# A change to a kernel

A Trainium2 kernel in raw Bass. Each change is traced through the code before it is run; then its result is given, and at the end why.

## The inputs

From the reference program:

~~~python
D_MODEL = 1024
BATCH = 1
SEQ = 256
DEPTH = 1
DEC_BATCH = 1
DEC_SEQ = 64
PAST_LEN = 128
CHUNK = 64
SSM_HEADS = 16
SSM_HEAD_DIM = 64
D_SSM = SSM_HEADS * SSM_HEAD_DIM
SSM_GROUPS = 2
D_STATE = 128
CONV_W = 4
D_CONV = D_SSM + 2 * SSM_GROUPS * D_STATE
SSD_CHUNK = CHUNK
ATT_HEADS = 8
ATT_HEAD_DIM = 64
D_ATT = ATT_HEADS * ATT_HEAD_DIM
LEFT_CHUNKS = 8
ATT_LEFT = LEFT_CHUNKS * CHUNK
BAND = ATT_LEFT + CHUNK
REL_CLIP = 128
ATT_SCALE = ATT_HEAD_DIM ** -0.5
D_MIX = D_SSM + D_ATT
D_IN_PROJ = D_SSM + D_CONV + SSM_HEADS + 3 * D_ATT
N_EXPERTS = 32
TOP_K = 4
D_FF = D_MODEL
SWIGLU_ALPHA = 1.702
SWIGLU_LIMIT = 7.0
MOE_BLOCK = 128
EPS = 1e-5
kernel_name = "hybrid_ssd_chunkattn_moe_stream_step"
_drawn_inputs = setup_inputs
def setup_inputs(seed: int = 0) -> dict:
    key = jax.random.key(seed)
    ks = jax.random.split(key, 25)
    f32 = jnp.float32
    nrm = lambda k, shape, s: jax.random.normal(k, shape, f32) * s
    att_rows = min(ATT_LEFT, PAST_LEN)
    dt0 = jnp.exp(jax.random.uniform(ks[10], (DEPTH, SSM_HEADS), f32, math.log(1e-3), math.log(1e-1)))
    return {
        'x_prompt': nrm(ks[0], (BATCH, SEQ, D_MODEL), 1.0),
        'x_sample': nrm(ks[1], (DEC_BATCH, DEC_SEQ, D_MODEL), 1.0),
        'cache_k': nrm(ks[2], (DEPTH, DEC_BATCH, att_rows, ATT_HEADS, ATT_HEAD_DIM), 1.0),
        'cache_v': nrm(ks[3], (DEPTH, DEC_BATCH, att_rows, ATT_HEADS, ATT_HEAD_DIM), 1.0),
        'state_conv': nrm(ks[4], (DEPTH, DEC_BATCH, CONV_W - 1, D_CONV), 1.0),
        'state_ssm': nrm(ks[5], (DEPTH, DEC_BATCH, SSM_HEADS, SSM_HEAD_DIM, D_STATE), 0.1),
        'norm_mix_g': 1.0 + nrm(ks[6], (DEPTH, D_MODEL), 0.02),
        'w_in': nrm(ks[7], (DEPTH, D_MODEL, D_IN_PROJ), D_MODEL ** -0.5),
        'conv_w': nrm(ks[8], (DEPTH, CONV_W, D_CONV), CONV_W ** -0.5),
        'conv_b': nrm(ks[9], (DEPTH, D_CONV), 0.02),
        'dt_bias': dt0 + jnp.log(-jnp.expm1(-dt0)),
        'a_log': jnp.log(jax.random.uniform(ks[11], (DEPTH, SSM_HEADS), f32, 1.0, 16.0)),
        'd_skip': 1.0 + nrm(ks[12], (DEPTH, SSM_HEADS), 0.1),
        'ssm_norm_g': 1.0 + nrm(ks[13], (DEPTH, D_SSM), 0.02),
        'att_norm_g': 1.0 + nrm(ks[14], (DEPTH, D_ATT), 0.02),
        'rel_bias_table': nrm(ks[15], (DEPTH, ATT_HEADS, 2 * REL_CLIP + 1), 0.1),
        'w_out': nrm(ks[16], (DEPTH, D_MIX, D_MODEL), D_MIX ** -0.5),
        'norm_ffn_g': 1.0 + nrm(ks[17], (DEPTH, D_MODEL), 0.02),
        'w_router': nrm(ks[18], (DEPTH, D_MODEL, N_EXPERTS), D_MODEL ** -0.5),
        'b_router': nrm(ks[19], (DEPTH, N_EXPERTS), 0.01),
        'w_gate_up': nrm(ks[20], (DEPTH, N_EXPERTS, D_MODEL, 2 * D_FF), D_MODEL ** -0.5),
        'b_gate_up': nrm(ks[21], (DEPTH, N_EXPERTS, 2 * D_FF), 0.02),
        'w_down': nrm(ks[22], (DEPTH, N_EXPERTS, D_FF, D_MODEL), D_FF ** -0.5),
        'b_down': nrm(ks[23], (DEPTH, N_EXPERTS, D_MODEL), 0.02),
        'norm_final_g': 1.0 + nrm(ks[24], (D_MODEL,), 0.02),
    }
def setup_inputs(seed=0):
    import zlib
    import numpy as np
    out = dict(_drawn_inputs(seed))
    spreads = {}
    factors = {'b_gate_up': 6.84, 'b_down': 7.736, 'norm_final_g': 2.837}
    for name, (base, spread) in spreads.items():
        noise = np.random.default_rng([zlib.crc32(name.encode()), seed]).standard_normal(out[name].shape)
        drawn = base * np.exp(spread * noise) if base else spread * noise
        out[name] = jnp.asarray(drawn.astype(out[name].dtype))
    for name, factor in factors.items():
        out[name] = (out[name] * factor).astype(out[name].dtype)
    return out
~~~

## The kernel

This version passes the check below. Parts that the changes do not touch are left out, as marked.

~~~python
import numpy as np
import concourse.bass as bass
from concourse import mybir
from contextlib import ExitStack
D = 1024
SP, SS = 256, 64
HEADS, P_HEAD, NSTATE, GROUPS = 16, 64, 128, 2
D_SSM = HEADS * P_HEAD
D_CONV = D_SSM + 2 * GROUPS * NSTATE
TAPS = 4
AH, AD = 8, 64
D_ATT = AH * AD
# ... lines 13 to 33 left out
HALF = 512
# ... lines 35 to 39 left out
GU_CHUNKS, DN_CHUNKS = 4, 2
# ... lines 41 to 44 left out
MAX_BLOCKS = NE + TC * TOPK // CAP
# ... lines 46 to 50 left out
def build(nc, x_prompt, x_sample, cache_k, cache_v, state_conv, state_ssm,
# ... lines 52 to 62 left out
    with ctx:
# ... lines 64 to 81 left out
        before = sb("before", [1, NE], i32)
# ... lines 83 to 155 left out
        xe = view(r6, 0, HALF)
# ... lines 157 to 228 left out
        names = """mix_in vectors_mm ident_ready x_turned rstd_mm raw_ev consts gain_in head_in late_in eps_ready par_ready cvhist_in ext_out bias_in sraw_in gfin_in ssq
# ... lines 230 to 233 left out
            sqrt3 rstd_ready xn_ready hf_mm hf_dve hf_act lgp_mm pl_ready lgt_mm chosen_ready chosen01_ready rexp pv_ready pos_mm first_ready zeros_ready route_ready p_ready xe_mm ct_mm xe_ev
            xt_mm xt_ev gu_mm gate_mm gs_used gs_used1 gs_used2 ds_used g_ready sig_ready glu_ready up_ready act_ready
            comb_mm o_ev c_ready at_mm at_ev d_mm yy_ready turns_ready turns_mm order_ready bej_ready bej_mm b_hi brow_ready yyl_ready sel_ready rows_in up_in
# ... lines 237 to 244 left out
        def bank(b, rows=128):
            return PS[0:rows, b, :]
# ... lines 247 to 255 left out
        def _(sp):
# ... lines 257 to 286 left out
            def load_expert(e, c):
                if c < GU_CHUNKS:
                    w, h, k0, k = w_gate_up[0], c // 2, 2 * (c % 2), 2
                else:
                    w, h, k0, k = w_down[0], c - GU_CHUNKS, 0, 4
                rows = w[bass.ds(e, 1)].rearrange("a (h p k) n -> p (a h) k n", h=2, p=128)
                if c == GU_CHUNKS - 1:
# ... lines 294 to 298 left out
            for c in range(GU_CHUNKS + DN_CHUNKS):
# ... lines 300 to 312 left out
            with sp.Fori(1, NE) as n:
                e = sp.value_load(order[0:1, bass.ds(n, 1)], min_val=0, max_val=NE - 1)
                first = sp.value_load(before[0:1, bass.ds(n, 1)], min_val=1, max_val=MAX_BLOCKS)
                for c in range(GU_CHUNKS + DN_CHUNKS):
                    sp.wait_ge(s[used[c]], first)
# ... lines 318 to 429 left out
        def _(act):
# ... lines 431 to 463 left out
            def copy_rows(dst, t, cols, b, func=ACT.Copy):
# ... lines 465 to 472 left out
            for c in range(4, CT):
                act.wait_ge(s["proj_mm"], c + 1)
                a.activation(pad[:, c, 3:3 + HC], PS[:, c % 4, 0:HC], ACT.Copy).then_inc(s["proj_ev"], 1)
# ... lines 476 to 493 left out
            def feature_out(c):
                a.activation(qk[:, c, :], PS[:, lane(), 0:HC], ACT.Copy).then_inc(s["lane_ev"], 1)
            def values_out(t):
                copy_rows(vt, t, slice(0, 512), lane()).then_inc(s["lane_ev"], 1)
            def keys_out(t):
                act.wait_ge(s["key_mm"], t + 1)
                a.activation(kt[0:ROWS[t], t, :], PS[0:ROWS[t], key_bank(t), :], ACT.Copy).then_inc(s["key_ev"], 1)
# ... lines 501 to 508 left out
            def state_rows(n, q, b):
                return a.activation(s_out[n][:, 4 * q:4 * q + 4, :], bank(b).rearrange("p (k n) -> p k n", k=4), ACT.Copy)
# ... lines 511 to 578 left out
            norm_ssd(2)
            for q in range(2):
                act.wait_ge(s["hst_mm"], q + 1)
                state_rows(1, q, 4 + q).then_inc(s["hst_ev"], 1)
            exponents(0)
            act.wait_ge(s["rec2"], 1)
            for q in range(2):
                a.activation(z[0:SS, 2, 512 * q:512 * q + 512], z[0:SS, 2, 512 * q:512 * q + 512], ACT.Identity,
                             scale=stat[0:SS, 18 + q:19 + q]).then_inc(s["mixn"], 1)
            exponents(1)
            act.wait_ge(s["cso_out"], 2 * 16)
            act.wait_ge(s["turn_mm"], 1)
            for k in range(8):
                last = mixed(2, k, 6, 64 * k)
            last.then_inc(s["mixS_ready"], 1)
            act.wait_ge(s["rows_in"], 3 * 16)
            a.activation(b_gu3[:, 0:D], b_gu[:, 0, :], ACT.Copy).then_inc(s["b_hi"], 1)
            exponents(2)
            act.wait_ge(s["up_in"], 7 * 16)
            a.activation(yy2[:, 0, :], b_dn, ACT.Copy).then_inc(s["b_hi"], 1)
            a.activation(b_gu3[:, D:2 * D], b_gu[:, 1, :], ACT.Copy).then_inc(s["b_hi"], 1)
            norm_att(0)
            exponents(3)
            act.wait_ge(s["sout_out"], 16)
            attended_out(0)
            exponents(4)
            norm_att(1)
            attended_out(1)
            exponents(5)
            act.wait_ge(s["vt_out"], NT * 16)
            def mean_square(t):
                rows = ROWS[t]
                act.wait_ge(s["out_ev"], (12, 14, OUT_PARTS)[t])
                step(a.activation(squares[0:rows], x[0:rows, t, :], ACT.Square, accum_out=stat[0:rows, t:t + 1]))
                a.activation(stat[0:rows, 3 + t:4 + t], stat[0:rows, t:t + 1], ACT.Sqrt,
                             scale=1.0 / D, bias=stat[0:rows, 10:11]).then_inc(s["sqrt3"], 1)
            def high_parts(t):
                act.wait_ge(s["xn_ready"], t + 1)
                a.activation(xb[t][0:ROWS[t], 0, :], xn[0:ROWS[t], t, :], ACT.Copy).then_inc(s["hi_ready"], 1)
            def middle_parts(t):
                act.wait_ge(s["rest_ready"], t + 1)
                a.activation(middle_part(t), remainder(t), ACT.Copy).then_inc(s["mid_ready"], 1)
            def normalised_rows(t):
                rows = ROWS[t]
                act.wait_ge(s["rstd_ready"], t + 1)
                a.activation(xn[0:rows, t, :], x[0:rows, t, :], ACT.Identity, scale=stat[0:rows, 6 + t:7 + t])\
                    .then_inc(s["xn_ready"], 1)
            def half_turned(t):
                rows = ROWS[t]
                act.wait_ge(s["hf_mm"], 2 * t + 2)
                a.activation(hfT[t][:, 4:8, :], PS[:, hf_banks(t)[1], :].rearrange("p (k n) -> p k n", k=4)[:, :, 0:rows],
                             ACT.Copy).then_inc(s["hf_act"], 1)
            mean_square(0)
            half_turned(0)
            norm_att(2)
            normalised_rows(0)
            mean_square(1)
            half_turned(1)
            normalised_rows(1)
            mean_square(2)
            normalised_rows(2)
            for t in range(NT):
                keys_out(t)
            for t in range(NT):
                high_parts(t)
            act.wait_ge(s["rexp"], 1)
            a.activation(expo[:, :, :], expo[:, :, :], ACT.Exp).then_inc(s["pv_ready"], 1)
            for free in ("at_ev", "yy_ready"):
                act.sem_inc(s[free], 1)
            act.wait_ge(s["xe_mm"], 1)
            a.activation(xe, bank(3), ACT.Copy).then_inc(s["xe_ev"], 1)
            act.wait_ge(s["gates_mm"], 1)
            a.activation(place[:, 0:256], PS[:, 4, 0:256], ACT.Copy)
            for h in range(2):
# ... lines 653 to 661 stand in the diff
                    a.activation(sg[:, part], ug[:, part], ACT.Sigmoid, scale=ALPHA).then_inc(s["sig_ready"], 1)
                act.wait_ge(s["ct_mm"], b + 1)
                act.wait_ge(s["comb_mm"], 5 * b + 5)
                a.activation(place[:, :], PS[:, 5, 0:128 * NT], ACT.Copy).then_inc(s["c_ready"], 1)
                if isinstance(b, int):
# ... lines 667 to 675 stand in the diff
            total = act.value_load(blocks[0:1, 0:1], min_val=NE, max_val=MAX_BLOCKS)
            with act.Fori(1, total) as b:
                expert_pass(b)
            a.activation(stat[:, 11:12], stat[:, 10:11], ACT.Sqrt)
            for t in range(2):
                act.wait_ge(s["o_ev"], 5 * total + 2 * t + 4)
                step(a.activation(r6[:, 0:D], x[:, t, :], ACT.Square, accum_out=stat[:, t:t + 1]))
                a.activation(stat[:, 3 + t:4 + t], stat[:, t:t + 1], ACT.Sqrt,
                             scale=1.0 / D, bias=stat[:, 10:11]).then_inc(s["sqrt4"], 1)
            act.wait_ge(s["o_ev"], 5 * total + 7)
            step(a.activation(r6[:, 0:HALF], x[:, 2, 0:HALF], ACT.Square, accum_out=stat[:, 2:3]))
            for h in range(2):
                other = slice(64 - 64 * h, 128 - 64 * h)
                last = a.activation(stat[64 * h:64 * h + 64, 12:13], stat[other, 2:3], ACT.Identity,
                                    scale=1.0 / D, bias=stat[other, 10:11])
            step(last)
            a.activation(stat[:, 5:6], stat[:, 2:3], ACT.Sqrt, scale=1.0 / D, bias=stat[:, 12:13]).then_inc(s["sqrt4"], 1)
        @block.vector
        def _(dve):
            v = nc.vector
            vc = [0]
            def step(ins):
                vc[0] += 1
                ins.then_inc(s["vchain"], 1)
                dve.wait_ge(s["vchain"], vc[0])
            step(v.memset(stat[:, :], 1.0))
            v.memset(stat[:, 10:11], EPS).then_inc(s["eps_ready"], 1)
            def raw_turned(h, t):
                rows = ROWS[t]
                dve.wait_ge(s["x_turned"], NT * h + t + 1)
                v.tensor_tensor(hT_raw[:, 4 * h:4 * h + 4, HCOL[t]:HCOL[t] + rows],
                                PS[:, turned_bank(h, t), :].rearrange("p (k n) -> p k n", k=4)[:, :, 0:rows],
                                bc(gmix[:, 4 * h:4 * h + 4].unsqueeze(2), 128, 4, rows), ALU.mult)\
                    .then_inc(s["hT_ready"], 1)
            def row_factor(t):
                rows = ROWS[t]
                dve.wait_ge(s["ssq"], t + 1)
                step(v.reciprocal(stat[0:rows, 6 + t:7 + t], stat[0:rows, 3 + t:4 + t]))
                v.tensor_scalar(diag[0:rows, t, :], ident[0:rows, :], stat[0:rows, 6 + t:7 + t], None, ALU.mult)\
                    .then_inc(s["hT_ready"], 1)
            def raw_features(c):
                dve.wait_ge(s["proj_mm"], c + 1)
                v.tensor_tensor(pad[:, c, 3:3 + HC], PS[:, c, 0:HC], rstd_cols, ALU.mult).then_inc(s["raw_ev"], 1)
            def normalised(h):
                v.tensor_tensor(hT[:, 4 * h:4 * h + 4, :], hT_raw[:, 4 * h:4 * h + 4, :],
                                bc(rstd_cols.unsqueeze(1), 128, 4, HC), ALU.mult).then_inc(s["hT_ready"], 1)
            dve.wait_ge(s["vectors_mm"], 1)
            step(v.tensor_copy(par[:, 0:8], PS[:, 6, 0:8]))
            for h in range(2):
                for t in range(NT):
                    raw_turned(h, t)
            for t in range(NT):
                row_factor(t)
            dve.wait_ge(s["consts"], 1)
            step(v.memset(rstd_cols[:, 256:259], 0.0))
            dve.wait_ge(s["rstd_mm"], 1)
            step(v.tensor_copy(rstd_cols[:, 0:256], PS[:, 5, 0:256]))
            step(v.tensor_copy(rstd_cols[:, 259:HC], PS[:, 5, 259:HC]))
            raw_features(0)
            normalised(0)
            raw_features(1)
            normalised(1)
            raw_features(2)
            raw_features(3)
            dve.wait_ge(s["head_in"], N_HEAD * 16)
            v.tensor_copy(ext[:, 0:256], tab[:, 1:NREL])
            v.tensor_copy(ext[:, 256:383], bc(tab[:, 2 * CLIP:NREL], AH, 127)).then_inc(s["ext_out"], 1)
            dve.wait_ge(s["vectors_mm"], 2)
            v.tensor_copy(par[:, 8:88], PS[:, 7, 8:88]).then_inc(s["par_ready"], 1)
            dve.wait_ge(s["par_ready"], 1)
            dve.wait_ge(s["vectors_mm"], 3)
            v.tensor_copy(prevT[:, :, :], PS[:, 6, 0:36].rearrange("p (k n) -> p k n", n=3)).then_inc(s["hist_ev"], 1)
            dve.wait_ge(s["hist_ev"], 1)
            for c in range(CT):
# ... lines 750 to 765 left out
            v.tensor_copy(ckT[:, :, :], bank(7).rearrange("p (k n) -> p k n", k=4)).then_inc(s["ck_ready"], 1)
            for q in range(2):
                dve.wait_ge(s["sraw_mm"], q + 1)
                v.tensor_copy(hst_s[:, 512 * q:512 * q + 512], bank(5 + q)).then_inc(s["sraw_ev"], 1)
# ... lines 770 to 841 left out
            def add_part(t, h, b, scale):
                if t < 2:
                    xx = x[:, t, 512 * h:512 * h + 512]
                    last = v.scalar_tensor_tensor(xx, bank(b), scale, xx, ALU.mult, ALU.add)
# ... lines 846 to 1052 left out
            def gathered(b):
                dve.wait_ge(s["xt_mm"], b + 1)
                v.tensor_tensor(xt, bank(3).rearrange("p (c h n) -> p c h n", c=4, h=2),
                                bc(gffn4[:, :, :].rearrange("p h c -> p c h").unsqueeze(3), 128, 4, 2, CAP),
                                ALU.mult).then_inc(s["xt_ev"], 1)
            def accumulate(n, i, banks):
# ... lines 1059 to 1061 left out
                v.scalar_tensor_tensor(xx, bank(banks[i]), gprev[:, t:t + 1], xx, ALU.mult, ALU.add).then_inc(s["o_ev"], 1)
# ... lines 1063 to 1084 left out
            step(v.tensor_scalar(few, key, own_key[:, 0:1], None, ALU.is_lt))
            step(v.tensor_reduce(turn_no, few, axis=X, op=ALU.add))
            step(v.tensor_scalar(at_turn[0:NE, 0, :], iota[0:NE, 0:NE + 1], turn_no[0:NE], own_key[0:NE, 1:2],
                                 ALU.is_equal, ALU.mult))
            v.tensor_scalar(at_turn[0:NE, 1, :], iota[0:NE, 0:NE + 1], turn_no[0:NE], pidx[0:NE],
                            ALU.is_equal, ALU.mult).then_inc(s["turns_ready"], 1)
            gathered(0)
            dve.wait_ge(s["turns_mm"], 1)
            step(v.tensor_copy(by_turn, PS[:, 2, 64:66 + 2 * NE].rearrange("p (a e) -> p a e", a=2)))
            step(v.tensor_tensor_scan(upto, by_turn[:, 0, 0:NE], zeros32, 0.0, ALU.add, ALU.add))
            step(v.tensor_tensor(few[0:1], upto[0:1], by_turn[0:1, 0, 0:NE], ALU.subtract))
            step(v.tensor_copy(before[:, :], few[0:1]))
            step(v.tensor_copy(order[:, :], by_turn[0:1, 1, 0:NE]))
            dve.sem_inc(s["order_ready"], 1)
            step(v.tensor_tensor(few, by_turn[:, 1, 1:NE + 1], by_turn[:, 1, 0:NE], ALU.subtract))
            step(v.tensor_scalar(done[:, 0, :], upto, pidx[:, 0:1], None, ALU.is_le))
            step(v.tensor_tensor(done[:, 1, :], done[:, 0, :], by_turn[:, 0, 0:NE], ALU.mult))
            step(v.tensor_tensor(done[:, 2, :], done[:, 0, :], few, ALU.mult))
            step(v.tensor_reduce(bej[:, :], done, axis=X, op=ALU.add))
            v.tensor_tensor(bej[:, 1:2], pidx[:, :], bej[:, 1:2], ALU.subtract).then_inc(s["bej_ready"], 1)
            one_hots(0)
            step(v.tensor_copy(blocks[:, :], upto[0:1, NE - 1:NE]))
            dve.wait_ge(s["pv_ready"], 1)
            step(v.tensor_tensor(expo[:, :, :], expo[:, :, :], chosen[:, :, :], ALU.mult))
            step(v.tensor_reduce(ps4[:, :], expo[:, :, :], axis=X, op=ALU.add))
            step(v.reciprocal(ps4[:, :], ps4[:, :]))
            dve.wait_ge(s["kt_out"], NT * 16)
            v.tensor_tensor(gates4, bc(expo[:, :, :].unsqueeze(2), 128, NT, 4, NE),
                            bc(ps4[:, :].unsqueeze(2).unsqueeze(3), 128, NT, 4, NE), ALU.mult).then_inc(s["gates_ready"], 1)
            dve.wait_ge(s["bej_mm"], 1)
            step(v.tensor_scalar(turn_of[:, :], PS[0:1, 3, 0:128], float(NE - 1), None, ALU.min))
            step(v.tensor_scalar(place_of[:, :], PS[0:1, 3, 128:256], 0.0, None, ALU.max))
            v.tensor_copy(expert_of[:, :], PS[0:1, 3, 256:384]).then_inc(s["route_ready"], 1)
            dve.wait_ge(s["gates_ready"], 1)
            step(v.tensor_copy(pg[:, :, NT:2 * NT].rearrange("p e t -> p t e"), gates4[:, :, 0, :]))
            step(v.tensor_copy(pg[SS:128, :, 2 * NT - 1:2 * NT].rearrange("p e t -> p t e"), gates4[0:SS, 2:3, 0, :]))
            dve.wait_ge(s["route_ready"], 1)
            dve.sem_inc(s["o_ev"], 2)
            dve.wait_ge(s["c_ready"], 1)
            for low in (NE, 3 * NE):
                step(v.tensor_tensor(place[low:low + NE, 0:256], PS[low:low + NE, 4, 0:256],
                                     place[low:low + NE, 0:256].bitcast(f32), ALU.subtract))
                own_cols = slice(256, TC) if low == NE else slice(TC, 384)
                v.tensor_tensor(place[low:low + NE, own_cols], PS[low:low + NE, 4, 256:TC],
                                place[low:low + NE, own_cols].bitcast(f32), ALU.subtract).then_inc(s["gates_held"], 1)
            dve.wait_ge(s["gates_held"], 2)
            dve.sem_inc(s["yyl_ready"], 1)
            def expert_pass(b, e, first=False):
                e_next = dve.value_load(expert_of[0:1, bass.ds(b + 1, 1)], min_val=0, max_val=NE - 1)
                j_next = dve.value_load(place_of[0:1, bass.ds(b + 1, 1)], min_val=0, max_val=TC // CAP - 1)
                if first:
                    positions_of(1, e_next)
                    first_one_hots(j_next)
                dve.wait_ge(s["gates_held"], b + 2)
                dve.wait_ge(s["ct_mm"], b + 1)
                if not first:
                    positions_of(b + 1, e_next)
                one_hots(j_next)
                dve.wait_ge(s["gs_used"], b + 1)
                selector(e_next)
                dve.wait_ge(s["gate_mm"], b + 1)
                for q in range(2):
                    part = slice(256 * q, 256 * q + 256)
                    v.tensor_scalar(ug[:, part], bank(0)[:, part], LIMIT, None, ALU.min).then_inc(s["g_ready"], 1)
                for q in range(2):
                    part = slice(256 * q, 256 * q + 256)
                    dve.wait_ge(s["sig_ready"], 2 * b + q + 1)
                    dve.wait_ge(s["g_ready"], 2 * b + 2)
                    v.tensor_tensor(sg[:, part], sg[:, part], ug[:, part], ALU.mult).then_inc(s["glu_ready"], 1)
                dve.wait_ge(s["gu_mm"], b + 1)
                v.tensor_scalar(uu, bank(1), LIMIT, -LIMIT, ALU.min, ALU.max).then_inc(s["up_ready"], 1)
                dve.wait_ge(s["glu_ready"], 2 * b + 2)
                dve.wait_ge(s["up_ready"], b + 1)
                v.scalar_tensor_tensor(ac, uu, 1.0, sg, ALU.add, ALU.mult).then_inc(s["act_ready"], 1)
                if first:
# ... lines 1160 to 1168 stand in the diff
                if first:
                    for t in range(NT):
                        rest(t)
                dve.wait_ge(s["yy_ready"], b + 2)
                v.tensor_tensor(yy2[:, 1, :], bank(2), yy2[:, 0, :].bitcast(f32), ALU.subtract)\
                    .then_inc(s["yyl_ready"], 1)
            expert_pass(0, 0, first=True)
            for t in range(NT):
                low_parts(t)
            total = dve.value_load(blocks[0:1, 0:1], min_val=NE, max_val=MAX_BLOCKS)
            with dve.Fori(1, total) as b:
                expert_pass(b, dve.value_load(expert_of[0:1, bass.ds(b, 1)], min_val=0, max_val=NE - 1))
            dve.wait_ge(s["gates_held"], total + 2)
            for i in range(5):
                accumulate(5 * total, i, LAST_BANKS)
            dve.wait_ge(s["gfin_in"], 3 * 16)
            for t in range(NT):
                dve.wait_ge(s["sqrt4"], t + 1)
                step(v.reciprocal(stat[:, 6 + t:7 + t], stat[:, 3 + t:4 + t]))
                if t < 2:
                    v.scalar_tensor_tensor(xn[:, t, :], x[:, t, :], stat[:, 6 + t:7 + t], gfin, ALU.mult, ALU.mult)\
                        .then_inc(s["fin_ready"], 1)
                else:
                    v.scalar_tensor_tensor(xn[:, t, 0:HALF], x[:, t, 0:HALF], stat[:, 6 + t:7 + t], gfin_halves, ALU.mult, ALU.mult)\
                        .then_inc(s["fin_ready"], 1)
        @block.tensor
        def _(pe):
            mm = nc.tensor.matmul
            def tr(out, in_):
                k = in_.shape[0]
                return nc.tensor.transpose(out, in_, ident[0:k, 0:k])
            def idle_products(b, n):
                for _ in range(n):
                    mm(PS[:, b, 384:512], ident[:, :], ident[:, :], start=True, stop=True)
            def raw_transposes(h, t):
                rows = ROWS[t]
                for q in range(4):
                    k = 4 * h + q
                    last = tr(PS[:, turned_bank(h, t), 128 * q:128 * q + rows], x[0:rows, t, 128 * k:128 * k + 128])
                last.then_inc(s["x_turned"], 1)
            pe.wait_ge(s["ident_ready"], 1)
            idle_products(3, START_IDLE)
            pe.wait_ge(s["mix_in"], 16)
            tr(PS[:, 6, 0:8], praw[0:8, :]).then_inc(s["vectors_mm"], 1)
            for t in range(NT):
                pe.wait_ge(x_in[t], 16)
                raw_transposes(0, t)
                idle_products(3, START_FILL[t])
            for t in range(NT):
                raw_transposes(1, t)
            idle_products(3, START_FILL[NT])
            n = [0]
            def group(emit):
                if n[0] >= 8:
                    pe.wait_ge(s["proj_ev"], n[0] - 3)
                elif n[0] >= 4:
                    pe.wait_ge(s["raw_ev"], n[0] - 3)
                last = emit(n[0] % 4)
                last.then_inc(s["proj_mm"], 1)
                n[0] += 1
            def chunk(i):
                pe.wait_ge(w_full[slot_of(i)], front_arrival(i))
                return ring[:, slot_of(i), :].rearrange("p (k n) -> p k n", k=KD)
            def features(w, m):
                def emit(b):
                    for k in range(KD):
                        last = mm(PS[:, b, 0:HC], w[:, k, 128 * m:128 * m + 128], hT[:, k, :],
                                  start=(k == 0), stop=(k == KD - 1))
                    return last
                return emit
            def rows_by(b, t, lhs, rhs, first, end):
                if t < 2:
                    return mm(PS[:, b, :], lhs, rhs, start=first, stop=end)
                for q in range(2):
                    last = mm(PS[64 * q:64 * q + 64, b, 0:256], lhs, rhs[:, 256 * q:256 * q + 256],
                              start=first, stop=end)
# ... lines 1245 to 1518 left out
            def att_part(n):
# ... lines 1520 to 1528 left out
                for c in range(4):
                    lhs, rhs = mixA[:, c, TCOL[t]:TCOL[t] + ROWS[t]], w[:, c, 512 * h:512 * h + 512]
                    if t < 2:
                        last = mm(bank(b), lhs, rhs, start=(c == 0), stop=(c == 3))
# ... lines 1533 to 1631 left out
            pe.wait_ge(s["chosen_ready"], 3)
            for at0 in (0, SS):
                mm(PS[at0:at0 + SS, 5, 0:NE], upper[0:SS, 0:SS], chosen[0:SS, 2, :], start=False, stop=True)
            mm(PS[:, 2, 0:NE], ones[0:SS, :], chosen[0:SS, 2, :], start=False, stop=True).then_inc(s["pos_mm"], 1)
            def gather_first(b):
                pe.wait_ge(s["first_ready"], 3 * b + 3)
                for t in range(NT):
                    for h in range(2):
                        last = mm(PS[64 * h:64 * h + 64, 3, :], pm32[0:ROWS[t], t, 64 * h:64 * h + 64],
                                  xn[0:ROWS[t], t, 512 * h:512 * h + 512], start=(t == 0), stop=(t == NT - 1))
                last.then_inc(s["xe_mm"], 1)
            def gather(b):
                pe.wait_ge(s["p_ready"], 3 * b + 3)
                pe.wait_ge(s["xb_ready"], NT)
                for t in range(NT):
                    for part in range(3 if t < 2 else 2):
                        for h in range(2):
                            last = mm(PS[64 * h:64 * h + 64, 3, :], pm[:, t, 64 * h:64 * h + 64],
                                      xb[t][:, part, 512 * h:512 * h + 512], start=(t == 0 and part == 0),
                                      stop=(t == NT - 1 and part == 1))
                last.then_inc(s["xe_mm"], 1)
            def turn(b):
                pe.wait_ge(s["xe_ev"], b + 1)
                for c in range(4):
                    last = tr(PS[:, 3, 128 * c:128 * c + 128], every_fourth(xe, c))
                last.then_inc(s["xt_mm"], 1)
            def places(b):
                if isinstance(b, int):
                    pe.wait_ge(s["p_ready"], 3 * b + 3)
                for t in range(2):
                    mm(PS[:, 5, 128 * t:128 * t + 128], pm[:, t, :], identb[:, :], start=True, stop=True)
                for h in range(2):
                    half = slice(64 * h, 64 * h + 64)
                    last = mm(PS[half, 5, 256 + 64 * h:320 + 64 * h], pm[half, 2, half], identb[half, half], start=True, stop=True)
                last.then_inc(s["ct_mm"], 1)
            def spread(t, part, banks):
                if t == 2:
                    last = mm(bank(banks[4]), place[:, 256:384], yy2[:, part, :], start=(part == 0), stop=(part == 1))
                    if part:
                        last.then_inc(s["comb_mm"], 1)
                    return
                for h in range(2):
                    half = slice(64 * h, 64 * h + 64)
                    last = mm(bank(banks[2 * t + h]), place[half, 128 * t:128 * t + 128], yy2[half, part, :],
                              start=(part == 0), stop=(part == 1))
                    if part:
                        last.then_inc(s["comb_mm"], 1)
            def combine(b):
                if isinstance(b, int):
                    pe.wait_ge(s["route_ready"], 1)
                pe.wait_ge(s["yyl_ready"], b + 2)
                pe.wait_ge(s["c_ready"], b + 2)
                pe.wait_ge(s["o_ev"], 5 * (b + 1) + 2)
                for t in range(NT):
                    if t == 1:
                        pe.wait_ge(s["g_ready"], 2 * (b + 1) + 2)
                    if t == 2:
                        pe.wait_ge(s["up_ready"], b + 2)
                    for part in range(2):
                        spread(t, part, OUT_BANKS)
            def combine_last(b):
                pe.wait_ge(s["c_ready"], b + 2)
                pe.wait_ge(s["o_ev"], 5 * (b + 1) + 2)
                for part in range(2):
                    pe.wait_ge(s[("yy_ready", "yyl_ready")[part]], b + 2)
                    for t in range(NT):
                        spread(t, part, LAST_BANKS)
            def gates_turned():
                pe.wait_ge(s["gates_ready"], 1)
                for t in range(NT):
                    last = tr(PS[:, 4, TCOL[t]:TCOL[t] + ROWS[t]], gates4[0:ROWS[t], t, :, :].rearrange("p a e -> p (a e)"))
                last.then_inc(s["gates_mm"], 1)
            def tables_turned():
                pe.wait_ge(s["bej_ready"], 1)
# ... lines 1706 to 1731 stand in the diff
                        k = 2 * c + kk
                        for h in range(2):
                            last = mm(PS[64 * h:64 * h + 64, m, :], xt[:, k % 4, k // 4, :],
                                      w[:, kk, D * m + 512 * h:D * m + 512 * h + 512],
                                      start=False, stop=(k == KD - 1))
                        return last
                    if c < GU_CHUNKS - 1:
                        for kk in range(2):
                            for m in range(2):
                                last = gate_up(kk, m)
                        last.then_inc(s[("gs_used", "gs_used1", "gs_used2")[c]], 1)
                    else:
                        for kk in range(2):
                            if kk == 1:
                                pe.wait_ge(half_full, 16 * n + 32)
                            last = gate_up(kk, 0)
                        last.then_inc(s["gate_mm"], 1)
                        for kk in range(2):
                            last = gate_up(kk, 1)
                        last.then_inc(s["gu_mm"], 1)
                combine(b - 1)
                pe.wait_ge(s["act_ready"], b + 1)
                pe.wait_ge(s["at_ev"], b + 1)
# ... lines 1755 to 1767 stand in the diff
                        for h in range(2):
                            last = mm(PS[64 * h:64 * h + 64, 2, :], at[:, kk, c, :],
                                      w[:, kk, 512 * h:512 * h + 512], start=(c == 0 and kk == 0),
                                      stop=(c == 1 and kk == 3))
                    last.then_inc(s[("ds_used", "d_mm")[c]], 1)
            idle_products(7, 5)
            pe.wait_ge(s["xn_ready"], NT)
            gather_first(0)
            idle_products(7, 2)
            turn(0)
            idle_products(7, 2)
            pe.wait_ge(s["key_ev"], NT)
            pe.wait_ge(s["turns_ready"], 1)
# ... lines 1781 to 1786 stand in the diff
            with pe.Fori(1, total) as b:
                expert_pass(b, pe.value_load(turn_of[0:1, bass.ds(b, 1)], min_val=0, max_val=NE - 1))
            combine_last(total - 1)
def head_of(group, n):
    return 4 * group + 2 * (n % 2) + n // 2
def backwards(v, at, n):
    return v[:, :, at:at - n:-1] if at >= n else v[:, :, at::-1]
def every_fourth(v, c):
    return v.rearrange("p (n k) -> p n k", k=4)[:, :, c]
def turned_bank(h, t):
    return ((0, 1, 2), (4, 5, 7))[h][t]
def key_bank(t):
    return (1, 4, 0)[t]
def lane_bank(n):
    return (7, 1)[n % 2]
def att_bank(n):
    return (7, 7, 7, 0, 7, 1)[n]
# ... lines 1804 to 1810 stand in the diff
    return (6, 1, 1)[t]
def hf_banks(t):
    return ((2, 3), (5, 6), (2, 3))[t]
def seg_ps(PS, rows):
    v = PS[0:rows, 2:4, 0:4 * rows]
    return v.rearrange("p b (h n) -> p b h n", n=rows)
_INS = ['x_prompt', 'x_sample', 'cache_k', 'cache_v', 'state_conv', 'state_ssm',
        'norm_mix_g', 'w_in', 'conv_w', 'conv_b', 'dt_bias', 'a_log', 'd_skip', 'ssm_norm_g',
        'att_norm_g', 'rel_bias_table', 'w_out', 'norm_ffn_g', 'w_router', 'b_router',
        'w_gate_up', 'b_gate_up', 'w_down', 'b_down', 'norm_final_g']
_OUTS = [(1, SP, D), (1, SS, D), (1, 1, SP, AH, AD), (1, 1, SP, AH, AD), (1, 1, TAPS - 1, D_CONV),
         (1, 1, HEADS, P_HEAD, NSTATE), (1, 1, SS, AH, AD), (1, 1, SS, AH, AD), (1, 1, TAPS - 1, D_CONV),
         (1, 1, HEADS, P_HEAD, NSTATE)]
def kernel(**inputs):
    import numpy as _np
    import concourse.bacc as _bacc
    from concourse import mybir as _mybir
    from concourse.bass_utils import run_bass_kernel_spmd as _run
    nc = _bacc.Bacc("TRN2", target_bir_lowering=False, num_devices=1)
    arrays, args = {}, []
    for name in _INS:
        a = _np.ascontiguousarray(inputs[name])
        arrays[f"in_{name}_dram"] = a
        args.append(nc.dram_tensor(f"in_{name}_dram", a.shape, _mybir.dt.from_np(a.dtype), kind="ExternalInput").ap())
    for i, shape in enumerate(_OUTS):
        args.append(nc.dram_tensor(f"out_{i}_dram", shape, _mybir.dt.float32, kind="ExternalOutput").ap())
    build(nc, *args)
    r = _run(nc, [arrays], core_ids=[0])
    return tuple(r.results[0][f"out_{i}_dram"] for i in range(len(_OUTS)))
~~~

## The check

Each version is built for the chip and then run in the instruction-level simulator with its race detector on. The run must end, and the outputs must be finite and agree with the reference within bounds. A version can fail by a data race, a semaphore race, a deadlock, NaN or inf, wrong values, a read of memory that it has not written, or a refusal by the build. The simulator fills memory that was never written with NaN and refuses most reads of bytes that still belong to an earlier tile.

## Change 1, to the kernel above

~~~diff
--- before.py
+++ after.py
@@ -653,9 +653,10 @@
                 last = a.activation(place[64 * h:64 * h + 64, 256 + 64 * h:320 + 64 * h], PS[64 * h:64 * h + 64, 4, 256:TC], ACT.Copy)
             last.then_inc(s["c_ready"], 1)
             a.activation(x[64:128, 2, 0:HALF], x[0:SS, 2, HALF:D], ACT.Copy).then_inc(s["rows_split"], 1)
-            def expert_pass(b):
-                act.wait_ge(s["xe_mm"], b + 2)
-                a.activation(xe, bank(3), ACT.Copy).then_inc(s["xe_ev"], 1)
+            def expert_pass(b, first=False):
+                if not first:
+                    act.wait_ge(s["xe_mm"], b + 2)
+                    a.activation(xe, bank(3), ACT.Copy).then_inc(s["xe_ev"], 1)
                 for q in range(2):
                     part = slice(256 * q, 256 * q + 256)
                     act.wait_ge(s["g_ready"], 2 * b + q + 1)
@@ -667,9 +668,12 @@
                     act.wait_ge(s["kt_out"], NT * 16)
                 act.wait_ge(s["at_mm"], b + 1)
                 a.activation(at.rearrange("p a b c -> p (a b c)"), bank(4), ACT.Copy).then_inc(s["at_ev"], 1)
+                if first:
+                    act.wait_ge(s["xe_mm"], b + 2)
+                    a.activation(xe, bank(3), ACT.Copy).then_inc(s["xe_ev"], 1)
                 act.wait_ge(s["d_mm"], b + 1)
                 a.activation(yy2[:, 0, :], bank(2), ACT.Copy).then_inc(s["yy_ready"], 1)
-            expert_pass(0)
+            expert_pass(0, first=True)
             for t in range(NT):
                 middle_parts(t)
             act.wait_ge(s["route_ready"], 1)
@@ -1160,9 +1164,12 @@
                     dve.wait_ge(s["rows_split"], 1)
                 accumulate(5 * b, 3, OUT_BANKS)
                 accumulate(5 * b, 0, OUT_BANKS)
-                gathered(b + 1)
+                if not first:
+                    gathered(b + 1)
                 for i in (1, 2, 4):
                     accumulate(5 * b, i, OUT_BANKS)
+                if first:
+                    gathered(b + 1)
                 dve.wait_ge(s["o_ev"], 5 * b + 7)
                 v.tensor_copy(gprev[:, :], pg[:, bass.ds(e, 1), NT:2 * NT].rearrange("p a n -> p (a n)"))\
                     .then_inc(s["gates_held"], 1)
@@ -1706,26 +1713,22 @@
                 for c in range(3):
                     last = tr(PS[0:1, 3, 128 * c:128 * c + 128], bej[:, c:c + 1])
                 last.then_inc(s["bej_mm"], 1)
-            def expert_pass(b, n, beside=None):
-                pe.wait_ge(s["xt_ev"], b + 1)
+            def bias_products(b):
                 pe.wait_ge(s["sel_ready"], b + 1)
-                if not beside:
-                    pe.wait_ge(s["o_ev"], 5 * b + 2)
                 for m in range(2):
                     for h in range(2):
                         mm(PS[64 * h:64 * h + 64, m, :], sel[:, :], b_gu3[:, D * m + 512 * h:D * m + 512 * h + 512],
                            start=True, stop=False)
+            def expert_pass(b, n, beside=None):
+                pe.wait_ge(s["xt_ev"], b + 1)
                 for c in range(GU_CHUNKS):
                     if beside and c == 1:
                         tables_turned()
                     if beside and c == 2:
                         gates_turned()
                         places(0)
-                    if c == GU_CHUNKS - 1:
-                        if beside:
-                            gather_first(1)
-                        else:
-                            gather(b + 1)
+                    if not beside and c == 2:
+                        gather(b + 1)
                     pe.wait_ge(w_full[EXPERT_SLOT[c]], expert_arrival(c) + 16 * n)
                     w = ring[:, EXPERT_SLOT[c], :].rearrange("p (k n) -> p k n", k=2)
                     def gate_up(kk, m):
@@ -1755,13 +1758,21 @@
                 for c in range(4):
                     last = tr(PS[:, 4, 128 * c:128 * c + 128], every_fourth(ac, c))
                 last.then_inc(s["at_mm"], 1)
-                turn(b + 1)
+                if not beside:
+                    turn(b + 1)
                 pe.wait_ge(s["c_ready"], b + 2)
                 places(b + 1)
                 pe.wait_ge(s["at_ev"], b + 2)
                 pe.wait_ge(s["o_ev"], 5 * b + 3)
                 for c in range(DN_CHUNKS):
                     i = GU_CHUNKS + c
+                    if c == 1:
+                        if beside:
+                            gather_first(1)
+                        pe.wait_ge(s["o_ev"], 5 * b + 7)
+                        bias_products(b + 1)
+                        if beside:
+                            turn(1)
                     pe.wait_ge(w_full[EXPERT_SLOT[i]], expert_arrival(i) + 16 * n)
                     w = ring[:, EXPERT_SLOT[i], :].rearrange("p (k n) -> p k n", k=4)
                     for kk in range(4):
@@ -1781,6 +1792,7 @@
             mm(PS[:, 2, 64:66 + 2 * NE], ones[0:NE, :], at_turn[0:NE].rearrange("p a e -> p (a e)"),
                start=True, stop=True).then_inc(s["turns_mm"], 1)
             pe.wait_ge(s["brow_ready"], 2)
+            bias_products(0)
             expert_pass(0, 0, beside=True)
             pe.wait_ge(s["zeros_ready"], 1)
             total = pe.value_load(blocks[0:1, 0:1], min_val=NE, max_val=MAX_BLOCKS)
@@ -1804,7 +1816,7 @@
 def lgt_bank(t):
     return (4, 0, 7)[t]
 OUT_BANKS = (6, 7, 0, 2, 1)
-LAST_BANKS = (6, 7, 0, 1, 5)
+LAST_BANKS = (6, 7, 3, 4, 5)
 def ssd_bank(n):
     return 0 if n < 2 else 7
 def att_turn_bank(t):
~~~

### Trace

1. The diff, hunk by hunk.
 - ACT `expert_pass`: for the first pass only, the `xe` copy (bank 3, `xe_mm`, `xe_ev`) moves from the top to after the `at` copy.
 - DVE: in the first pass, `gathered(1)` (bank 3, `xt`, `xt_mm`, `xt_ev`) moves behind accumulates 1, 2, 4.
 - PE: the bias products (banks 0 and 1, `sel_ready`) become a function, and the `o_ev` 5b+2 wait at pass start goes. `gather(b+1)` moves from c=3 to c=2, and `gather_first(1)` leaves the gate/up loop.
 - PE down loop: at c=1 come `gather_first(1)` (first pass), an `o_ev` 5b+7 wait, `bias_products(b+1)` and `turn(1)` (first pass).
 - PE before pass 0: `bias_products(0)`.
 - `LAST_BANKS`: (6,7,0,1,5) becomes (6,7,3,4,5).

2. Counts of `o_ev`. DVE gives 2 by `dve.sem_inc(s["o_ev"], 2)`, then five per pass in the order i = 3, 0, 1, 2, 4. After pass b it stands at 5b+7: 7 after pass 0, 12 after pass 1, 5·total+2 after pass total−1. The new wait therefore means that all five accumulates of pass b are done.

3. Are banks 0 and 1 free when bias(b+1) writes them in pass b? Their readers are the `min` into `ug` (bank 0), the `uu` clamp (bank 1), and accumulates i=2 (bank 0) and i=4 (bank 1), since `OUT_BANKS = (6, 7, 0, 2, 1)`. The first two end before `act_ready` b+1, which PE waited for earlier. The last two are counted in 5b+7. The dropped wait for the next pass would have been 5(b+1)+2 = 5b+7, the same number moved earlier.

4. Do the written-bits survive until the gate/up products? Bias writes with `start=True, stop=False`, and `gate_up` follows with `start=False`. Between them in issue order come `turn(1)` (bank 3, first pass) and down c=1 (bank 2). `gather` at c=2 starts a group in bank 3. The Trainium skill's PSUM page says a first matmul clears bits only in its own 2 KiB bank and written quadrants, so banks 0 and 1 keep theirs. `combine(b)` restarts banks 0 and 1 only after the gate/up products of pass b+1. The down group in bank 2 likewise stays whole across the inserted block.

5. `sel`. `bias_products(1)` waits `sel_ready` 2, and `bias_products(b+1)` waits b+2. DVE pass b runs `selector(e_next)` after `gs_used` b+1, given at c=0 of PE pass b, well before down c=1. The next overwrite waits `gs_used` b+2, which comes after bias(b+1) on PE. The body of `selector` is left out, but the original counting needed that same b+2 at the next pass's start. No circular wait arises.

6. `bias_products(0)` loses the preceding `xt_ev` 1 wait. Who still reads banks 0 and 1? `key_bank` is (1,4,0), and `pe.wait_ge(s["key_ev"], NT)` precedes. Router reads through `lgt_bank` on DVE precede `turns_ready`, also waited. `b_gu3` is covered by `brow_ready` 2, still ahead of the call. Between `turns_ready` and the end of `gathered(0)` DVE has only `gathered(0)`, on bank 3.

7. First-pass wait chain. PE passes combine(−1), `act_ready` 1, the at transposes (`at_mm` 1), `c_ready` 2, places(1), `at_ev` 2, `o_ev` 3 and down c=0. It then runs gather_first(1) (`xe_mm` 2), waits `o_ev` 7, runs bias(1), and in turn(1) waits `xe_ev` 2. ACT gives `c_ready` 2, `at_ev` 2 (one was pre-given), then meets `xe_mm` 2, copies `xe`, gives `xe_ev` 2, and only then waits `d_mm` 1. DVE reaches `o_ev` 7 with no need of `xt_mm`, since `gathered(1)` is now behind the accumulates. With `gathered(1)` ahead, this chain would have locked. It closes.

8. Bank 3 in pass 0. `tables_turned` writes after `xt_ev` 1. DVE reads the tables before `route_ready`, and `first_ready` 6 comes from later DVE work. gather_first(1) waits for 6. ACT reads, `xe_ev` 2 gates turn(1), DVE reads after `xt_mm` 2, and pass 1 begins with `xt_ev` 2. Its gather(2) comes later still.

9. Does `rest(t)` or the later ACT middle part reach `xn` before gather_first(1) has read it? `rest` stays after `gathered(1)`, which waits `xt_mm` 2, after the gather. `middle_parts` follows the whole ACT pass. `xt` itself is rewritten only after PE finished pass 0's `gate_up`.

10. Where does `pm32` live? Before, gather_first(1) preceded `gate_mm` 1, hence every write of `ug`, `sg`, `ac` and `at`; now it follows them. If `pm32` shared bytes with one of those, this would be a fault. Its declaration is left out, and no printed line shows overlap. `one_hots(j_next)` already wrote `pm` without waiting for that gather, so `pm` is separate. `xe` is held across `sg` and `ac` in ordinary passes, so its later copy meets no overlap with those two.

11. A middle pass, b=5. gather(6) at c=2 waits `p_ready` 21. DVE's `one_hots` for 6 needs `gates_held` 7 and `ct_mm` 6, both from pass 4. Bank 3 is free by `xt_ev` 6. ACT copies on `xe_mm` 7, and turn(6) follows on `xe_ev` 7. DVE does `gathered(6)` before `o_ev` 32, and PE waits for 32 only after turn(6). No cycle.

12. Last pass, b = total−1. bias(total) leaves unused sums in banks 0 and 1. The lookup of `expert_of` at b+1 existed before and is clamped. `combine_last` uses bank 3: is `gathered(total)` done reading? `o_ev` 5·total+2 is given by i=4, issued after it; the skill's PSUM page calls the VectorE queue strict FIFO, and this is an instruction's own completion increment. Bank 4: the ACT read is closed by `at_ev` b+2. Bank 5: places(total) comes earlier on PE, with no reader left. Bank 2 is read for `yyl_ready`, but is not a target. `accumulate(5 * total, i, LAST_BANKS)` uses the same tuple, in emission order.

13. bias(total) reads `sel` and `b_gu3` later than any earlier read did. Whether the late `gfin` load lands on those bytes stands in omitted lines; nothing printed shows it.

14. Weighing: no printed line gives a race, a lock or a lost sum. The riskiest new access is bias(b+1) into banks 0 and 1 in the middle of pass b, closed by `pe.wait_ge(s["o_ev"], 5 * b + 7)` together with `act_ready`. The remaining doubt is hidden aliasing of `pm32`, or of the bias operands at the end. A pass is the forecast.

Verdict before the run: it passes the check (chance of passing: 77 in 100).

### Result

The version passed the check. It also gave the right result on a Trainium2 chip.

## Why change 1 passed

A near version deadlocked:

~~~text
DeadlockException: Deadlock detected!
simulate(): machine quiescent with 13 timeline(s) still parked — deadlock:
  Core 0: PE waits for DVE, DVE waits for ACT, ACT waits for PE.
  The program has branches, so an instruction said to be still to come may never run.
  Core 0: PE is stuck at I-2741 (Matmult, kernel.py:1669): up_ready (Sem208) is 0 and must be >= 1. DVE I-1430 (TensorScalarPtr, kernel.py:1155) would add 1, but comes 4 instructions after I-1424, where DVE is stuck; 1 more instruction would add to it.
[cut]
~~~

From that version to this one:

~~~diff
--- before.py
+++ after.py
@@ -654,7 +654,8 @@
             last.then_inc(s["c_ready"], 1)
             a.activation(x[64:128, 2, 0:HALF], x[0:SS, 2, HALF:D], ACT.Copy).then_inc(s["rows_split"], 1)
-            def expert_pass(b):
-                act.wait_ge(s["xe_mm"], b + 2)
-                a.activation(xe, bank(3), ACT.Copy).then_inc(s["xe_ev"], 1)
+            def expert_pass(b, first=False):
+                if not first:
+                    act.wait_ge(s["xe_mm"], b + 2)
+                    a.activation(xe, bank(3), ACT.Copy).then_inc(s["xe_ev"], 1)
                 for q in range(2):
                     part = slice(256 * q, 256 * q + 256)
@@ -668,7 +669,10 @@
                 act.wait_ge(s["at_mm"], b + 1)
                 a.activation(at.rearrange("p a b c -> p (a b c)"), bank(4), ACT.Copy).then_inc(s["at_ev"], 1)
+                if first:
+                    act.wait_ge(s["xe_mm"], b + 2)
+                    a.activation(xe, bank(3), ACT.Copy).then_inc(s["xe_ev"], 1)
                 act.wait_ge(s["d_mm"], b + 1)
                 a.activation(yy2[:, 0, :], bank(2), ACT.Copy).then_inc(s["yy_ready"], 1)
-            expert_pass(0)
+            expert_pass(0, first=True)
             for t in range(NT):
                 middle_parts(t)
@@ -1161,7 +1165,10 @@
                 accumulate(5 * b, 3, OUT_BANKS)
                 accumulate(5 * b, 0, OUT_BANKS)
-                gathered(b + 1)
+                if not first:
+                    gathered(b + 1)
                 for i in (1, 2, 4):
                     accumulate(5 * b, i, OUT_BANKS)
+                if first:
+                    gathered(b + 1)
                 dve.wait_ge(s["o_ev"], 5 * b + 7)
                 v.tensor_copy(gprev[:, :], pg[:, bass.ds(e, 1), NT:2 * NT].rearrange("p a n -> p (a n)"))\
@@ -1810,5 +1817,5 @@
     return (4, 0, 7)[t]
 OUT_BANKS = (6, 7, 0, 2, 1)
-LAST_BANKS = (6, 7, 0, 1, 5)
+LAST_BANKS = (6, 7, 3, 4, 5)
 def ssd_bank(n):
     return 0 if n < 2 else 7
~~~

The place most easily broken is pass 0, where `gather_first(1)` now comes after `combine(-1)` on PE. `combine` waits there for `up_ready` at least 1.

In the near version ACT began every pass with `act.wait_ge(s["xe_mm"], b + 2)`, which is 2 in pass 0. That second increment comes only from `gather_first(1)`. ACT therefore never reached its two Sigmoids. DVE is likely parked on `sig_ready`, since its stuck point lies before the clamp into `uu` (the message names I-1424, not its semaphore). I-1430, which would raise `up_ready`, never ran, and PE stayed at I-2741. That is the cycle the message prints: PE for DVE, DVE for ACT, ACT for PE.

Here `if not first:` skips the early wait, and the `xe` copy follows the `at` copy. Sigmoids, clamp, `combine(-1)` and `at_ev` all proceed first.

A second cycle lies behind it. PE waits for `o_ev` 7 before `turn(1)`, while `gathered(1)` waits for `xt_mm` 2 from that turn. Moving `gathered` behind accumulates 1, 2 and 4 opens it; that cycle alone was not run.

The deciding rule comes from the code: a wait must not stand ahead of work that its own producer needs first. The message confirms the first cycle.

The trace in hindsight. The forecast was right. Step 7 decided it: it walked PE, ACT and DVE through pass 0 with `xe_mm` 2, `xe_ev` 2 and `o_ev` 7, and saw that `gathered(1)` ahead of the accumulates would lock. It passed over the link that the near run hit, from `sig_ready` to `up_ready` to `combine(-1)`, so the need for the moved ACT wait was closed only implicitly. One remark in step 12 is not borne out: it calls the lookup of `expert_of` clamped, but the printed lines clamp only `turn_of` and `place_of`, while `expert_of` is a plain `tensor_copy` whose load merely names `min_val` and `max_val`; nothing in the verdict hangs on it. Steps 5, 6, 10 and 13 rested partly on left-out lines: the body of `selector`, the router's reads, the place of `pm32`, and the load of `gfin`. The simulator pass settles these doubts for the checker, and the chip run gave the right result.

To carry over. When a producer is moved later on one engine's queue, list every wait it now stands behind, and check that each engine consuming it does not wait for it before giving the increments those waits need. Do this separately for the first pass where its order differs.
